# A change to a kernel

A Trainium2 kernel in raw Bass. Each change is traced through the code before it is run; then its result is given, and at the end why.

## The inputs

From the reference program:

~~~python
D_MODEL = 1024
BATCH = 1
SEQ = 256
DEPTH = 2
N_A = DEPTH // 2
N_B = DEPTH - N_A
CONV_W = 3
HEAD_DIM = 64
N_HEADS = D_MODEL // HEAD_DIM
N_KV_HEADS = 4
GROUP = N_HEADS // N_KV_HEADS
WINDOW = 128
BLOCK = 128
ROT_DIM = HEAD_DIM // 4
ROPE_THETA = 500000.0
D_FF = ((8 * D_MODEL // 3 + 255) // 256) * 256
EPS = 1e-6
NEG = -1e30
DEPTH_2 = 1
MLA_HEADS = 8
Q_LORA_RANK = 256
KV_LORA_RANK = 128
QK_NOPE_DIM = 64
QK_ROPE_DIM = 32
V_HEAD_DIM = 64
MLA_SCALE = (QK_NOPE_DIM + QK_ROPE_DIM) ** -0.5
Q_BLOCK = 128
RET_HEADS = 8
RET_HEAD_DIM = 64
RET_CHUNK = 128
D_MIX = MLA_HEADS * V_HEAD_DIM + RET_HEADS * RET_HEAD_DIM
D_FF_2 = 2816
ROPE_THETA_2 = 10000.0
IN_SIZES = (Q_LORA_RANK, KV_LORA_RANK, QK_ROPE_DIM,
            RET_HEADS * RET_HEAD_DIM, RET_HEADS * RET_HEAD_DIM,
            RET_HEADS * RET_HEAD_DIM, RET_HEADS * RET_HEAD_DIM)
D_IN = sum(IN_SIZES)
SPLIT_POINTS = tuple(int(s) for s in np.cumsum(IN_SIZES)[:-1])
_drawn_inputs = setup_inputs
def setup_inputs(seed=0):
    out = dict(first_inputs(seed))
    for name, value in second_inputs(seed + 1).items():
        if name != "x":
            out[name + "_2"] = value
    return out
def setup_inputs(seed=0):
    import zlib
    import numpy as np
    out = dict(_drawn_inputs(seed))
    spreads = {}
    factors = {'b_sinks': 4.022,
     'ffn1_norm_2': 8.0,
     'mix_norm_2': 7.213,
     'q_norm_2': 8.0,
     'kv_norm_2': 8.0,
     'ffn2_norm_2': 23.341}
    for name, (base, spread) in spreads.items():
        noise = np.random.default_rng([zlib.crc32(name.encode()), seed]).standard_normal(out[name].shape)
        drawn = base * np.exp(spread * noise) if base else spread * noise
        out[name] = __import__('jax').numpy.asarray(drawn.astype(out[name].dtype))
    for name, factor in factors.items():
        out[name] = (out[name] * factor).astype(out[name].dtype)
    return out
~~~

## The kernel

This version passes the check below. Parts that the changes do not touch are left out, as marked.

~~~python
import math
from contextlib import ExitStack
import numpy as np
import concourse.bass as bass
from concourse import mybir
F32 = mybir.dt.float32
F32R = mybir.dt.float32r
BF16 = mybir.dt.bfloat16
I32 = mybir.dt.int32
ALU = mybir.AluOpType
ACT = mybir.ActivationFunctionType
AX = mybir.AxisListType
P = 128
D = 1024
KT = D // P
SEQ = 256
EPS = 1e-6
NEG = -1e30
HEADS, KV_HEADS, HD = 16, 4, 64
PAIRS = HEADS // 2
ROT_HALF = 8
MLA_HEADS, NOPE, PE_DIM, QK = 8, 64, 32, 96
Q_RANK, KV_RANK = 256, 128
LATENT = Q_RANK + KV_RANK + PE_DIM
RET_HEADS, RHALF = 8, 32
MLA_SCALE = QK ** -0.5
CHUNK = 1024
RING = 12
RAW = 4
EARLY = 4
class Phase:
    def __init__(self, mixer, index, first_chunk, first_block):
        self.mixer, self.index = mixer, index
        self.nb, self.cols, self.kd = (8, 384, 1) if mixer else (11, 512, 2)
        self.cg = KT * self.cols // CHUNK
        self.first_chunk, self.first_block = first_chunk, first_block
        self.chunks = self.nb * (self.cg + self.kd)
    def g_chunk(self, b):
        return self.first_chunk + b * self.cg + max(b - 1, 0) * self.kd
    def d_chunk(self, b):
        return self.first_chunk + min(b + 2, self.nb) * self.cg + b * self.kd
FIRST = KT * 384 // CHUNK
MIX = Phase(True, 0, -FIRST, 0)
FFN1 = Phase(False, 1, MIX.first_chunk + MIX.chunks, MIX.nb)
B_FIRST = FFN1.first_chunk + FFN1.chunks
B_WO = B_FIRST + 12
FFN2 = Phase(False, 3, B_WO + 8, FFN1.first_block + FFN1.nb)
FFN3 = Phase(False, 4, FFN2.first_chunk + FFN2.chunks, FFN2.first_block + FFN2.nb)
C_FIRST = FFN3.first_chunk + FFN3.chunks
C_X = [C_FIRST, C_FIRST + 4, C_FIRST + 8, C_FIRST + 15, C_FIRST + 19]
C_U = C_FIRST + 12
C_WO = C_X[4] + 4
FFN4 = Phase(False, 6, C_WO + 8, FFN3.first_block + FFN3.nb)
N_CHUNKS = FFN4.first_chunk + FFN4.chunks
B_INDEX, C_INDEX, LAST = 2, 5, 7
POST_NORMS = 4
GAIN = {0: 0, 1: 8, 2: 16, "q": 24, 3: 32, 4: 40, 5: 48, 6: 56}
GAIN_LAT = 64
CONV = 67
FEATS = CONV + 24
C_ID, C_FEATS = 0, 128
C_ROPE = C_FEATS + FEATS
C_MASK = C_ROPE + 32
C_INV = C_MASK + 2 * P
C_REL = C_INV + 32
C_HALF = C_REL + 4 * P
CONSTS = C_HALF + 2
# ... lines 68 to 75 stand in the diff
def heads_of(n):
    a, b = n // 3, n % 3
    return (0, a, 0, 4, 1) if b == 0 else (1, a, 2 * (b - 1), 2, 2)
def exps_until(n, p):
    return 2 * sum(heads_of(i)[3] for i in range(n)) + (p + 1) * heads_of(n)[3]
def columns(n, p):
    t, a, first, count, _ = heads_of(n)
    return slice(8 * a + 4 * p + first, 8 * a + 4 * p + first + count)
def walk_prep(step, t, phase):
    step("turn", t, phase)
    step("parts", t, phase)
def split(step, c):
    step("high", c)
    step("low", c)
def refill(step, freed, n=None):
# ... lines 91 to 130 stand in the diff
    step("D", 1, 0, shift)
    step("T", 1, 1, shift)
# ... lines 133 to 146 stand in the diff
        freed += [*range(g + 2, g + ph.cg), ph.d_chunk(b - 1)]
    else:
        step("R", g + 1, ph.cg - 1, shift)
    step("T", 1, b, shift)
    if b < ph.nb - 2:
        step("R", ph.d_chunk(b - 1), ph.kd, shift)
    step("Y", 1, b, shift)
def walk_last_follower(ph, step, freed):
    b = ph.nb - 1
    g = ph.g_chunk(b)
    early = 0 if ph.mixer else 2
    step("R", g, early, 0)
    step("G", 1, b, 0)
    step("turn", 0, ph.index + 1)
    step("D", 1, b - 1, 0)
    step("parts", 0, ph.index + 1)
    freed += [*range(g + early, g + ph.cg), *range(ph.d_chunk(b - 1), ph.d_chunk(b - 1) + ph.kd)]
    step("T", 1, b, 0)
    if ph.mixer:
        step("Y", 1, b, 0)
    refill(step, freed, 2 if ph.mixer else 3)
def last_product(ph, step, freed):
    step("D", 1, ph.nb - 1, 0)
    step("tail", 1, ph.index)
    freed += range(ph.d_chunk(ph.nb - 1), ph.d_chunk(ph.nb - 1) + ph.kd)
def walk_mixer(ph, step, freed):
    for s in range(ph.nb):
        walk_block_step(ph, s, 0, step, freed)
    step("D", 0, ph.nb - 1, 0)
    step("tail", 0, ph.index)
    step("join", 0, ph.index)
    walk_last_follower(ph, step, freed)
def walk_ffn_step(ph, s, shift, step, freed, open_end=None):
    step("G", 0, s, shift)
    if s == 0:
        if open_end:
            open_end()
            step("T", 0, 0, shift)
            refill(step, freed, 1)
            step("join", 1, ph.index - 1)
            refill(step, freed, 2)
        else:
            walk_prep(step, 1, ph.index)
            step("T", 0, 0, shift)
            refill(step, freed)
        return
    if s == 1 and open_end:
        walk_prep(step, 1, ph.index)
    step("V", 0, s, shift)
    if s >= 2:
        step("T", 1, s - 2, shift)
    step("D", 0, s - 1, shift)
    refill(step, freed)
    walk_ffn_follower(ph, s - 1, shift, step)
def walk_ffn_follower(ph, b, shift, step):
    g, first, last = ph.g_chunk(b), b == 0, b == ph.nb - 1
    early = 2 if first else 3
    step("R", g, early, shift)
    step("G", 1, b, shift)
    if not last:
        step("V", 1, b, shift)
        step("T", 0, b + 1, shift)
    step("R", g + early, ph.cg - early, shift)
    if not first:
        step("D", 1, b - 1, shift)
    if not first and not last:
        step("R", ph.d_chunk(b - 1), ph.kd, shift)
def walk_ffn(eng, ph, step, trips, freed, open_end=None):
# ... lines 215 to 217 left out
    with eng.Fori(0, trips) as turn:
        for s in range(3, 3 + per):
            walk_ffn_step(ph, s, turn, step, freed)
# ... lines 221 to 223 left out
    if ph is FFN4:
        step("T", 1, last - 1, 0)
        walk_ffn_follower(ph, last, 0, step)
        step("T", 1, last, 0)
        step("D", 0, last, 0)
        step("D", 1, last, 0)
        step("finish",)
        return
    step("D", 0, last, 0)
    step("tail", 0, ph.index)
    step("join", 0, ph.index)
    step("T", 1, last - 1, 0)
# ... lines 236 to 318 left out
    for kt in range(3, 6):
# ... lines 320 to 327 left out
    for kt in range(6, 8):
# ... lines 329 to 344 left out
    for kt in range(5, 7):
# ... lines 346 to 428 left out
    refill(step, freed, 1)
    project(4, 1, 3)
    step("decay", 6)
    step("RPV", 0)
    step("RS", 1)
    step("RM", 1)
    step("decay", 7)
    refill(step, freed, 1)
    output(0, 0)
    step("RPV", 1)
    step("RS", 2)
    step("gate", 1)
    step("SQ", 0)
    step("RM", 2)
    refill(step, freed, 1)
    output(0, 1)
    step("MAT", 1)
    step("RPV", 2)
    step("RS", 3)
    step("RM", 3)
    refill(step, freed, 1)
    step("silu",)
    output(0, 2)
    step("VAR", 0)
    step("GNvar", 0)
    step("RPV", 3)
    refill(step, freed, 1)
    step("SQ", 1)
    output(0, 3)
    step("GNout", 0)
    step("VAR", 1)
    step("GNvar", 1)
    output(1, 0)
    step("GNout", 1)
    refill(step, freed, 1)
    output(1, 1)
    step("GT", 0)
    step("RY", 0)
    output(1, 2)
    step("RL", 0)
    step("GT", 1)
    step("RY", 1)
    output(1, 3)
    step("RL", 1)
    refill(step, freed, 4)
    for kt in range(4, 8):
        output(0, kt)
    step("tail", 0, C_INDEX)
    step("join", 0, C_INDEX)
    for kt in range(4, 6):
        output(1, kt)
    refill(step, freed, 1)
    walk_prep(step, 0, C_INDEX + 1)
    for kt in range(6, 8):
        output(1, kt)
    step("tail", 1, C_INDEX)
    step("join", 1, C_INDEX)
    refill(step, freed, 2)
# ... lines 487 to 509 stand in the diff
    def end_of_attention():
        step("O", 1, KT - 1)
        freed.append(B_WO + KT - 1)
        step("tail", 1, B_INDEX)
    walk_ffn(eng, FFN1, lambda *a: step(*a, ph=FFN1), 4, freed, lambda: end_of(MIX))
    walk_attention(lambda *a: step(*a, ph=None), freed, lambda: end_of(FFN1))
    walk_ffn(eng, FFN2, lambda *a: step(*a, ph=FFN2), 4, freed, end_of_attention)
    walk_ffn(eng, FFN3, lambda *a: step(*a, ph=FFN3), 4, freed, lambda: end_of(FFN2))
    walk_latent(lambda *a: step(*a, ph=None), freed, lambda: end_of(FFN3))
    walk_ffn(eng, FFN4, lambda *a: step(*a, ph=FFN4), 3, freed)
def two_pi_parts():
    parts, rest = [], 2 * math.pi
    for _ in range(5):
        unit = 2.0 ** (math.floor(math.log2(rest)) - 6)
        parts.append(math.floor(rest / unit) * unit)
        rest -= parts[-1]
    return parts
def build(nc, x_in, x_turned, stream, consts_in, table_in, pos_in, posts_in, out):
    with ExitStack() as ctx:
        def sem(name):
            return ctx.enter_context(nc.semaphore(name))
        def rows2(name):
            return [sem(f"{name}{t}") for t in range(2)]
        at = [(nc.sbuf_base + 63) // 64 * 64]
        def place(name, shape, dt, offset=None):
            size = int(np.prod(shape[1:])) * (2 if dt == BF16 else 4)
            if offset is None:
                offset = at[0]
                at[0] += (size + 63) // 64 * 64
            assert offset + size <= nc.sbuf_usable_end, (name, offset + size)
            return nc.alloc_sbuf_tensor_at(name, shape, dt, offset=offset)
        raw = place("raw", [P, RAW * CHUNK], F32)
        w_high_at = at[0]
        w_high = place("w_high", [P, RING * CHUNK], F32R)
        w_low = place("w_low", [P, RING * CHUNK], F32R)
        xTh = [place(f"xTh{t}", [P, KT, P], F32R) for t in range(2)]
        xt_at = at[0]
        xTl = [place(f"xTl{t}", [P, KT, P], F32R) for t in range(2)]
        xt = [place(f"xt{t}", [P, D], F32, xt_at + 4 * D * t) for t in range(2)]
        h = [place(f"h{t}", [P, D], F32) for t in range(2)]
        post = place("post", [P, D], F32)
        junk = [place(f"junk{t}", [P, D], BF16) for t in range(2)]
        consts = place("consts", [P, CONSTS], F32)
        table = place("table", [P, TAB], F32)
        stat = place("stat", [P, 64], F32)
        pos_i = place("pos_i", [P, 2], I32)
        trig = place("trig", [P, 8, 64], F32)
        decay_t = place("decay_t", [P, 8, 16], F32)
        mx = [place(f"mx{t}", [P, 16], F32) for t in range(2)]
        negm = [place(f"negm{t}", [P, 16], F32) for t in range(2)]
        lsum = [place(f"lsum{t}", [P, 16], F32) for t in range(2)]
        lrec = [place(f"lrec{t}", [P, 16], F32) for t in range(2)]
        gn = [place(f"gn{i}", [P, 4, 8], F32) for i in range(2)]
        nsink = place("nsink", [P, 16], F32)
        at[0] += (w_high_at - at[0]) % 512
        actT_at = at[0]
        aTh = [place(f"aTh{t}", [P, 2, P], F32R) for t in range(2)]
# ... lines 567 to 570 left out
        hg = [place(f"hg{t}", [P, D], F32) for t in range(2)]
# ... lines 572 to 645 left out
        pD = [ctx.enter_context(nc.psum_tensor(f"pD{t}", [P, D], F32)) for t in range(2)]
# ... lines 647 to 711 left out
        def gate_bank(ph, t, b):
            return pD[t][:, 512:D] if ph.mixer and b == 0 else pG[t][:]
# ... lines 714 to 751 left out
        def _(sp):
            def start(ph):
# ... lines 754 to 761 left out
                sp.dma_start(xt[0][:, 512:D], x_turned[0, :, 512:D]).then_inc(xt_right, 16)
# ... lines 763 to 783 left out
            def low(c, ph):
                load_behind(c, 0)
            def refill(first, n, shift, ph):
                for c in range(first + RING, first + RING + n):
                    if c < N_CHUNKS:
                        load_behind(c, shift)
# ... lines 790 to 798 left out
            steps = dict(start=start, low=low, R=refill, V=V, finish=finish)
            walk(sp, lambda name, *a, ph=None: steps[name](*a, ph) if name in steps else None)
        @block.gpsimd
        def _(pool):
# ... lines 803 to 806 left out
                pool.wait_ge(pool_chain, links[0])
            def start(ph):
                link(pool.memset(half_neg, -0.5))
                link(pool.memset(one_neg, -1.0))
                for i in range(3):
                    pool.memset(cv[i][:, 0:2], 0.0).then_inc(halo_zero, 1)
            def load_tables():
                pool.wait_ge(w_split, TABLES_AFTER)
                pool.dma_start(table[:], table_in).then_inc(tables_loaded, 16)
                pool.dma_start(consts[:, C_ROPE:CONSTS], consts_in[:, C_ROPE:CONSTS]).then_inc(tables_loaded, 16)
                pool.dma_start(pos_i[:], pos_in).then_inc(tables_loaded, 16)
                pool.dma_start(post[:], posts_in[0].partition_broadcast(P)).then_inc(post_loaded, 16)
            def tables():
                pool.wait_ge(tables_loaded, 48)
                link(pool.tensor_copy(pos_f, pos_i[:]))
                for t in range(2):
                    link(pool.tensor_scalar(ang[:, 32 * t:32 * t + 32], inv_freq, pos_f[:, t:t + 1], None, ALU.mult))
                magic = 1.5 * 2.0 ** 23
                for unit in (4096.0, 1.0):
                    link(pool.tensor_scalar(kang, ang, 1.0 / (unit * 2 * math.pi), magic, ALU.mult, ALU.add))
                    link(pool.tensor_scalar(kang, kang, magic, None, ALU.subtract))
                    for part in two_pi_parts():
                        link(pool.tensor_scalar(tang, kang, -part * unit, None, ALU.mult))
                        link(pool.tensor_tensor(ang, ang, tang, ALU.add))
                link(pool.tensor_scalar(cang, ang, math.pi / 2, None, ALU.add))
                link(pool.tensor_scalar(tang, cang, math.pi, -2 * math.pi, ALU.is_gt, ALU.mult))
                link(pool.tensor_tensor(cang, cang, tang, ALU.add))
                link(pool.tensor_scalar(cang, cang, 3.1415925, -3.1415925, ALU.min, ALU.max))
                pool.tensor_scalar(ang, ang, 3.1415925, -3.1415925, ALU.min, ALU.max).then_inc(angles_ready, 1)
                dec = table[:, T_DECAY:T_DECAY + 16]
                link(pool.tensor_scalar(lg_r2, dec, -1.0, 0.0, ALU.mult, ALU.max))
                link(pool.tensor_scalar(lg_ax, dec, 0.0, None, ALU.max))
                pool.tensor_tensor(lg_ax, lg_ax, lg_r2, ALU.add).then_inc(angles_ready, 1)
            def log_decays():
                pool.wait_ge(e_ready, 1)
                link(pool.tensor_scalar(lg_s, lg_e, 2.0, None, ALU.add))
                link(pool.tensor_tensor(lg_s, lg_s, one_neg, ALU.pow))
                link(pool.tensor_tensor(lg_s, lg_s, lg_e, ALU.mult))
                link(pool.tensor_tensor(lg_z, lg_s, lg_s, ALU.mult))
                link(pool.tensor_scalar(lg_p, lg_z, 1.0 / 17, 1.0 / 15, ALU.mult, ALU.add))
                for n in (13, 11, 9, 7, 5, 3, 1):
                    link(pool.tensor_tensor(lg_p, lg_p, lg_z, ALU.mult))
                    link(pool.tensor_scalar(lg_p, lg_p, 1.0 / n, None, ALU.add))
                link(pool.tensor_tensor(lg_p, lg_p, lg_s, ALU.mult))
                link(pool.tensor_scalar(lg_p, lg_p, 2.0, None, ALU.mult))
                link(pool.tensor_tensor(lg_p, lg_p, lg_r2, ALU.add))
                pool.tensor_scalar(lg, lg_p, -1.0, None, ALU.mult).then_inc(lg_ready, 1)
            def low_right(t, high, low, number):
                pool.wait_ge(xh_ready[t], 2 * number + 2)
                pool.tensor_tensor(low[t][:, 4:8, :].rearrange("p k r -> p (k r)"), hg[t][:, 512:1024],
                                   high[t][:, 4:8, :].rearrange("p k r -> p (k r)").bitcast(F32),
                                   ALU.subtract).then_inc(xT_right[t], 1)
            def second(t, ph):
                low_right(t, x2h, x2l, x_number(B_INDEX, 1))
            def root(t, p):
                pool.wait_ge(ss_ready[t], 2 * (p + 1))
                link(pool.tensor_scalar(ms[t], ss[t][:, 0:1], ss[t][:, 1:2], EPS, ALU.add, ALU.add))
                pool.tensor_tensor(rr[t], ms[t], half_neg[:, 0:1], ALU.pow).then_inc(r_ready[t], 1)
            def norm(t, ph):
                root(t, 0)
            def parts(t, p, ph):
                low_right(t, xTh, xTl, x_number(p))
                if p > 0:
                    root(t, p)
                if t == 1 and p == 0:
                    load_tables()
                    tables()
                if t == 1 and p == B_INDEX + 1:
                    log_decays()
            def tail(t, k, ph):
                if k < POST_NORMS:
                    pool.wait_ge(pss_ready[t], 2 * (k + 1))
                    link(pool.tensor_scalar(pms[t], pss[t][:, 0:1], pss[t][:, 1:2], EPS, ALU.add, ALU.add))
                    pool.tensor_tensor(prr[t], pms[t], half_neg[:, 0:1], ALU.pow).then_inc(pr_ready[t], 1)
                    if t == 1:
                        pool.wait_ge(h_ready[0], 2 * (k + 1))
                        pool.wait_ge(h_ready[1], 2 * (k + 1))
                        pool.dma_start(post[:], posts_in[k + 1].partition_broadcast(P)).then_inc(post_loaded, 16)
            def rope(t, part, ph):
                if t == 0 and part == 0:
                    return
                pool.wait_ge(qkv_ready[t], 2 + part)
                n = 8 if part else 12
                qk = qkv[t][:, (1024 if part else 256):(1536 if part else 1024)].rearrange("p (a f) -> p a f", f=HD)
                a, b = qk[:, :, 0:ROT_HALF], qk[:, :, ROT_HALF:2 * ROT_HALF]
                co, si = (rope1[:, t, i, :].unsqueeze(1).broadcast_to([P, n, ROT_HALF]) for i in range(2))
                tmp = [x[:, 0:n, :] for x in rtmp]
                pool.wait_ge(rope_done, 2 * (2 * part + t))
                pool.tensor_tensor(tmp[0], a, co, ALU.mult)
                pool.tensor_tensor(tmp[1], b, si, ALU.mult)
                pool.tensor_tensor(tmp[2], b, co, ALU.mult)
                link(pool.tensor_tensor(tmp[3], a, si, ALU.mult))
                pool.tensor_tensor(a, tmp[0], tmp[1], ALU.subtract).then_inc(rope_done, 1)
                pool.tensor_tensor(b, tmp[2], tmp[3], ALU.add).then_inc(rope_done, 1)
            def S(n, ph):
                for p in range(2):
                    if n == 0:
                        pool.wait_ge(tables_loaded, 48)
                    else:
                        pool.wait_ge(p_ready, exps_until(n - 1, p))
                    _, _, _, count, keys = heads_of(n)
                    pool.tensor_copy(unit(sm, n, p, 1)[:, :, P * keys:P * keys + 1],
                                     table[:, T_SINK:T_SINK + 16][:, columns(n, p)].unsqueeze(2)).then_inc(sink_set, 1)
            def LAT(t, ph):
                pool.wait_ge(lat_ss, 2 * t + 2)
                link(pool.tensor_scalar(lms[t][:, 0:1], lss[t][:, 0:1], 1.0 / Q_RANK, EPS, ALU.mult, ALU.add))
                link(pool.tensor_scalar(lms[t][:, 1:2], lss[t][:, 1:2], 1.0 / KV_RANK, EPS, ALU.mult, ALU.add))
                pool.tensor_tensor(lrr[t], lms[t], half_neg[:, 0:2], ALU.pow).then_inc(lr_ready, 1)
            def VC(t, ph):
                pool.wait_ge(vm_ready, t + 1)
                z = rv[t][:].rearrange("p (a f) -> p a f", f=HD)
                pool.tensor_tensor(z, z, gn[t][:, 0, :].unsqueeze(2).broadcast_to([P, RET_HEADS, HD]), ALU.subtract).then_inc(vc_ready, 1)
            def decay(hd, ph):
                pool.wait_ge(dm_exp, 3 * (hd + 1))
                pool.tensor_tensor(dm[hd][:, P:2 * P], dm[hd][:, P:2 * P], dtmp[hd % 2][:], ALU.mult).then_inc(dm_ready, 1)
            def GNvar(part, ph):
                g = gn[part]
                pool.wait_ge(gn_var, part + 1)
                pool.tensor_tensor(g[:, 3, :], g[:, 2, :], half_neg, ALU.pow).then_inc(gn_r, 1)
            def finish(ph):
                def weighted(t, cols):
                    return pool.tensor_tensor(hg[t][:, cols], h[t][:, cols], post[:, cols], ALU.mult)
                pool.wait_ge(post_loaded, 16 * (POST_NORMS + 1))
                pool.wait_ge(end_m, 1)
                pool.tensor_tensor(rr[0], ms[0], half_neg[:, 0:1], ALU.pow).then_inc(end_r, 1)
                pool.wait_ge(h_ready[1], 2 * FFN4.index + 1)
                weighted(1, slice(0, 512)).then_inc(end_w, 1)
                pool.wait_ge(end_m, 2)
                pool.tensor_tensor(rr[1], ms[1], half_neg[:, 0:1], ALU.pow).then_inc(end_r, 1)
            steps = {f.__name__: f for f in (start, parts, norm, second, finish, tail, rope, S, LAT, VC, decay, GNvar)}
            in_loop = ("G", "D", "T", "Y", "R")
            def step(name, *args, ph=None):
                if name in steps:
                    steps[name](*args, ph)
            walk(NoLoop(), lambda name, *a, ph=None: None if name in in_loop else step(name, *a, ph=ph))
        @block.scalar
        def _(sc):
# ... lines 944 to 952 left out
            def refill(first, n, shift, ph):
                for c in range(first + RING, first + RING + n):
                    if c < N_CHUNKS:
                        split_high(c + shift * RING, c, shift)
# ... lines 957 to 961 left out
            def high(c, ph):
                split_high(c, c, 0)
            def square(t, p, half):
# ... lines 965 to 969 left out
                sc.activation(junk[t][:, cols], h[t][:, cols], ACT.Square, scale=D ** -0.5,
                              accum_out=ss[t][:, half:half + 1]).then_inc(ss_ready[t], 1)
            def high_parts(t, high, n):
                for half in range(2):
                    sc.wait_ge(hg_ready[t], n + half + 1)
                    sc.activation(high[t][:, 4 * half:4 * half + 4, :].rearrange("p k r -> p (k r)"),
                                  hg[t][:, 512 * half:512 * half + 512], ACT.Copy).then_inc(xh_ready[t], 1)
            def norm(t, ph):
                square(t, 0, 0)
                square(t, 0, 1)
            def turn(t, p, ph):
                if p > 0:
                    square(t, p, 0)
            def parts(t, p, ph):
# ... lines 984 to 990 left out
            def finish(ph):
# ... lines 992 to 996 left out
                sc.activation(junk[1][:, third], h[1][:, third], ACT.Square, scale=D ** -0.5,
                              accum_out=ss[1][:, 1:2]).then_inc(ss_ready[1], 1)
                sc.wait_ge(h_ready[1], 2 * (LAST - 1) + 3)
                sc.activation(junk[1][:, fourth], h[1][:, fourth], ACT.Square, scale=D ** -0.5,
# ... lines 1001 to 1009 left out
            def tail(t, k, ph):
                if k < POST_NORMS:
                    for half in range(2):
                        branch_done(sc, t, k, half)
                        cols = slice(512 * half, 512 * half + 512)
                        sc.activation(junk[t][:, cols], pD[t][:, cols], ACT.Square, scale=D ** -0.5,
                                      accum_out=pss[t][:, half:half + 1]).then_inc(pss_ready[t], 1)
            def G(t, b, shift, ph):
# ... lines 1018 to 1020 left out
                elif ph.mixer and b == 0:
# ... lines 1022 to 1026 left out
                sc.activation(gate[t][:], gate_bank(ph, t, b)[:, 0:256], ACT.Copy if ph.mixer else ACT.Silu,
                              scale=rr[t]).then_inc(gate_ready[t], 1)
            def T(t, b, shift, ph):
                if ph.mixer:
# ... lines 1031 to 1042 left out
                else:
                    if t == 1 and b:
                        sc.wait_ge(w_freed, freed_by(ph, b - 1, True) + shift * RING)
                    if turned_by_pe(ph, t, b):
                        sc.wait_ge(actT_psum[t], MIX.nb + network(ph) + 1)
# ... lines 1048 to 1054 left out
            def Y(t, b, shift, ph):
# ... lines 1056 to 1069 left out
            def E(n, ph):
                t, count = heads_of(n)[0], heads_of(n)[3]
                for p in range(2):
# ... lines 1073 to 1076 left out
                    first = columns(n, p).start
                    for x in range(count):
                        sc.activation(unit(pr, n, p, 1)[:, x, :], unit(sm, n, p, 1)[:, x, :], ACT.Exp,
                                      bias=negm[t][:, first + x:first + x + 1],
                                      accum_out=lsum[t][:, first + x:first + x + 1]).then_inc(p_ready, 1)
# ... lines 1082 to 1180 left out
            steps = dict(start=start, exp_table=exp_table, high=high, R=refill, turn=turn, parts=parts, norm=norm, second=second, finish=finish,
                         tail=tail, G=G, T=T, Y=Y, proj=proj, QKT=QKT, E=E, PT=PT, AT=AT, X=X, LAT=LAT, U=U, MT=MT, ME=ME, MPT=MPT, RT=RT, decay=decay, gate=gate_r, silu=silu, MAT=MAT, SQ=SQ, RY=RY)
            walk(sc, lambda name, *a, ph=None: steps[name](*a, ph) if name in steps else None)
        @block.vector
        def _(ve):
# ... lines 1186 to 1195 left out
            def refill(first, n, shift, ph):
                for c in range(first + RING, first + RING + n):
                    if c < N_CHUNKS:
                        split_low(c + shift * RING, c)
# ... lines 1200 to 1205 left out
            def low(c, ph):
# ... lines 1207 to 1215 left out
            def low_left(t, high, low, number):
                ve.wait_ge(xh_ready[t], 2 * number + 1)
                ve.tensor_tensor(low[t][:, 0:4, :].rearrange("p k r -> p (k r)"), hg[t][:, 0:512],
                                 high[t][:, 0:4, :].rearrange("p k r -> p (k r)").bitcast(F32),
                                 ALU.subtract).then_inc(xT_left[t], 1)
            def turn(t, p, ph):
# ... lines 1222 to 1229 left out
            def parts(t, p, ph):
# ... lines 1231 to 1285 left out
            def G(t, b, shift, ph):
                n = ph.first_block + b + 1 + shift * (RING // (ph.cg + ph.kd))
                ve.wait_ge(gate_ready[t], n)
                if ph.mixer:
# ... lines 1290 to 1300 left out
            def T(t, b, shift, ph):
                n = ph.first_block + b + 1 + shift * (RING // (ph.cg + ph.kd))
                if ph.mixer:
# ... lines 1304 to 1317 left out
            def Y(t, b, shift, ph):
# ... lines 1319 to 1458 left out
                ve.tensor_tensor(gated, gated, r, ALU.mult).then_inc(gs_ready, 1)
            def RY(t, ph):
                ve.wait_ge(catT_psum[t], 1)
                ve.wait_ge(ros_ready, 2)
                ve.tensor_tensor(yo[t][:].rearrange("p (i r) -> p i r", i=4), roS[:, :, P * t:P * (t + 1)],
                                 pG[t][:].rearrange("p (i r) -> p i r", i=4), ALU.mult).then_inc(yo_ready, 1)
            def MAT(t, ph):
                ve.wait_ge(cath_ready[t], 1)
                ve.tensor_tensor(xTl[t][:, 0:4, :].rearrange("p k r -> p (k r)"), pD[t][:, 512:1024],
                                 xTh[t][:, 0:4, :].rearrange("p k r -> p (k r)").bitcast(F32), ALU.subtract).then_inc(catT_ready[t], 1)
            def RL(t, ph):
                ve.wait_ge(cath_ready[t], 2)
                ve.tensor_tensor(xTl[t][:, 4:8, :].rearrange("p k r -> p (k r)"), yo[t][:],
                                 xTh[t][:, 4:8, :].rearrange("p k r -> p (k r)").bitcast(F32), ALU.subtract).then_inc(catT_ready[t], 1)
            steps = dict(start=start, low=low, R=refill, turn=turn, parts=parts, second=second, finish=finish, tail=tail, join=join, G=G, V=V, T=T, Y=Y,
                         rope=rope, QKT=QKT, S=S, N=N, AT=AT, LAT=LAT, U=U, RROPE=RROPE, RSUM=RSUM, MT=MT, MS=MS, MN=MN, VC=VC, RT=RT, RM=RM, GNvar=GNvar, GNout=GNout,
                         MAT=MAT, RY=RY, RL=RL)
            walk(ve, lambda name, *a, ph=None: steps[name](*a, ph) if name in steps else None)
        @block.tensor
        def _(pe):
            def three_passes(dst, ah, al, where, n, start, stop):
                hi, lo = w_high[:, where:where + n], w_low[:, where:where + n]
                pe.matmul(dst, ah, hi, start=start, stop=False)
                pe.matmul(dst, ah, lo, start=False, stop=False)
                return pe.matmul(dst, al, hi, start=False, stop=stop)
            def turned(dst, src):
                return pe.transpose(dst, src, ident)
            def start(ph):
                pe.wait_ge(warm_ready, 1)
                for _ in range(WARM_UPS):
                    pe.matmul(pD[1][:, 0:512], warm[:, 0:P], warm[:], start=True, stop=True)
                pe.wait_ge(ident_loaded, 16)
            def first(t, ph):
                for kt in range(KT):
                    if kt % 4 == 0:
                        pe.wait_ge(hg_ready[t], kt // 4 + 1)
                    if t == 0:
                        for i in range((kt * MIX.cols + CHUNK - 1) // CHUNK, ((kt + 1) * MIX.cols - 1) // CHUNK + 1):
                            pe.wait_ge(first_loaded[i], 16)
                    mm = pe.matmul(gate_bank(MIX, t, 0)[:, 0:MIX.cols], hg[t][:, kt * P:(kt + 1) * P],
                                   first_w[:, kt * MIX.cols:(kt + 1) * MIX.cols], start=kt == 0, stop=kt == KT - 1)
                mm.then_inc(first_done1 if t else g_done0, 1)
            def turn(t, p, ph):
                if p == 0:
                    return
                for kt in range(KT):
                    if kt % 4 == 0:
                        pe.wait_ge(h_ready[t], 2 * (p - 1) + kt // 4 + 1)
                    mm = turned((pG, pT)[kt // 4][t][:, kt % 4 * P:(kt % 4 + 1) * P], h[t][:, kt * P:(kt + 1) * P])
                    if kt % 4 == 3:
                        mm.then_inc(hT_psum[t], 1)
            def G(t, b, shift, ph):
                if ph.mixer and b == 0:
                    return
                c0 = ph.g_chunk(b)
                have = 0
                if b and not ph.mixer:
                    pe.wait_ge(act_ready[t], ph.first_block + b + shift * (RING // (ph.cg + ph.kd)))
# ... lines 1517 to 1524 stand in the diff
                    mm = three_passes(pG[t][:, 0:ph.cols], xTh[t][:, kt, :], xTl[t][:, kt, :], slot(c0 + kt * ph.cols // CHUNK) + kt * ph.cols % CHUNK, ph.cols,
                                      kt == 0, kt == KT - 1)
                    have = need
                    if t == 1 and (kt + 1) * ph.cols // CHUNK > kt * ph.cols // CHUNK:
                        mm.then_inc(w_freed, 1)
                    if t == 0 and kt == KT - 1:
                        mm.then_inc(g_done0, 1)
            def turn_gated(t, b, ph):
                pe.wait_ge(act_ready[t], ph.first_block + b + 1)
                turned(pT[t][:, 0:P], gate[t][:, 0:P])
# ... lines 1535 to 1541 stand in the diff
                    turned(pT[t][:, 0:P], act[t][:, 0:P])
                    turned(pT[t][:, P:2 * P], act[t][:, P:2 * P]).then_inc(actT_psum[t], 1)
            def Dn(t, b, shift, ph):
                n = ph.first_block + b + 1 + shift * (RING // (ph.cg + ph.kd))
                pe.wait_ge(aT_ready[t], n)
                last = b == ph.nb - 1
                order = [(k, half) for k in range(ph.kd) for half in range(2)]
                if last:
                    order.sort(key=lambda x: x[1])
                ends = ph is FFN4 and last and t == 1
                for k, half in order[:2] if ends else order:
                    c = ph.d_chunk(b) + k
                    if t == 0 and (half == 0 or not last):
                        pe.wait_ge(w_split, c + 1 + shift * RING)
                    mm = three_passes(pD[t][:, 512 * half:512 * half + 512], aTh[t][:, k, :], aTl[t][:, k, :],
                                      slot(c) + 512 * half, 512, b == 0 and k == 0, last and k == ph.kd - 1)
                    if t == 1 and half == 1:
                        mm.then_inc(w_freed, 1)
                    elif last and k == ph.kd - 1:
                        mm.then_inc(d_done0 if half else d_half[t], 1)
                for quarter in (2, 3) if ends else ():
                    dst = pT[0][:, 0:256] if quarter == 3 else pD[1][:, 512:768]
                    for k in range(ph.kd):
                        mm = three_passes(dst, aTh[t][:, k, :], aTl[t][:, k, :], slot(ph.d_chunk(b) + k) + 256 * quarter, 256,
                                          quarter == 3 and k == 0, k == ph.kd - 1)
                        if quarter == 3:
                            mm.then_inc(w_freed, 1)
                        elif k == ph.kd - 1:
                            mm.then_inc(d_quarter, 1)
            def proj(j, t, c, ph):
                dst = pG[t][:] if j == 2 else pD[t][:, 512 * j:512 * j + 512]
                high, low = (x2h, x2l) if j else (xTh, xTl)
                if c % 2 == 0:
                    x_made(pe, t, x_number(B_INDEX, 1 if j else 0), (c // 2,))
                if j == 2 and c == 0:
                    x_made(pe, t, x_number(B_INDEX, 1))
                w = B_FIRST + 4 * j + c
                if t == 0:
                    pe.wait_ge(w_split, w + 1)
                for i in range(2):
                    kt = 2 * c + i
                    mm = three_passes(dst, high[t][:, kt, :], low[t][:, kt, :], slot(w) + 512 * i, 512, kt == 0, kt == KT - 1)
                if t == 1:
                    mm.then_inc(w_freed, 1)
                elif c == 3:
                    mm.then_inc(q_done0, 1)
            def QKT(t, part, ph):
                pe.wait_ge(rope_done, 2 * (2 * part + t + 1))
                if part == 0:
                    for i in range(2):
                        mm = turned(pD[t][:, P * i:P * (i + 1)], qkv[t][:, 256 + P * i:256 + P * (i + 1)])
                    mm.then_inc(qkT_psum[t], 1)
                for i in range(4):
                    first = 512 + 512 * part + P * i
                    mm = turned((pG[t][:] if part else pD[t][:, 512:1024])[:, i * P:(i + 1) * P], qkv[t][:, first:first + P])
                mm.then_inc(qkT_psum[t], 1)
            def S(n, ph):
                t, a, first, count, keys = heads_of(n)
# ... lines 1600 to 1608 left out
                for x in range(count):
                    for p in range(2):
                        part = slice(HD * p, HD * p + HD)
                        mm = pe.matmul(pT[p][:, P * keys * x:P * keys * (x + 1)], qT[t][part, 4 * a + first + x, :],
# ... lines 1613 to 1626 left out
            def PV(n, ph):
                t, a, first, count, keys = heads_of(n)
                turned_copied(n)
                for kt in range(keys):
                    for p in range(2):
                        kv = 2 * a + p
                        mm = pe.matmul(pv_bank(t, a)[HD * p:HD * p + HD, P * first:P * (first + count)],
# ... lines 1634 to 1766 left out
            def VAR(part, ph):
# ... lines 1768 to 1772 left out
                for i in range(2):
                    for t in range(2):
                        first = 8 * part + 4 * t + 2 * i
                        mm = pe.matmul(pT[0][:, first:first + 2], sq[part][:, SEQ * i + P * t:SEQ * i + P * (t + 1)], half_mean,
# ... lines 1777 to 1792 left out
            steps = dict(start=start, turn=turn, first=first, G=G, D=Dn, T=T, proj=proj, QKT=QKT, S=S, PT=PT, PV=PV, O=O, X=X, LAT=LAT_,
                         U=U, MT=MT, MS=MS, MPT=MPT, MPV=MPV, RT=RT, RS=RS, RPV=RPV, VAR=VAR, GT=GT, Oc=Oc)
            walk(pe, lambda name, *a, ph=None: steps[name](*a, ph) if name in steps else None)
class NoLoop:
    def Fori(self, first, last):
        return ExitStack()
def weight_chunks(w):
    parts = []
# ... lines 1801 to 1805 left out
    def blocks(ph, inputs, output):
        found = {}
        wide = ph.cols // len(inputs)
        for b in range(ph.nb):
# ... lines 1810 to 1812 left out
            for k in range(ph.kd):
                q = np.arange(P)
                rows = P * b + q if ph.mixer else 2 * P * b + 64 * (q % 4) + 32 * k + q // 4
                found[ph.d_chunk(b) + k] = output[rows]
        parts.extend(found[c] for c in sorted(found))
    a_in = w["a_w_in"][0]
    blocks(MIX, [a_in[:, D * i:D * (i + 1)] for i in range(3)], w["a_w_out"][0])
# ... lines 1820 to 1825 left out
    parts.extend(sliced(np.concatenate([kv[:, 256:], kv[:, :256]], axis=1)))
    order = [head_at(i, p) for i in range(PAIRS) for p in range(2)]
    q = w["b_w_q"][0].reshape(D, HEADS, HD)[:, order, :].reshape(D, D)
    for j in range(2):
        parts.extend(sliced(q[:, 512 * j:512 * j + 512]))
    parts.extend(w["b_w_o"][0].reshape(HEADS, HD, D)[order].reshape(KT, P, D))
# ... lines 1832 to 1834 left out
    parts.extend(sliced(w_in[:, 0:LATENT], 512 - LATENT))
    uq, ukv = w["w_uq_2"][0], w["w_ukv_2"][0].reshape(KV_RANK, MLA_HEADS, 2, HD)
    pad = np.zeros((P, CHUNK - uq.shape[1]), uq.dtype)
    for i in range(4):
        if i == 2:
            parts.extend(np.concatenate([uq[P * k:P * (k + 1)], pad], axis=1) for k in range(2))
            parts.append(ukv.transpose(0, 2, 1, 3).reshape(P, CHUNK))
        parts.extend(sliced(w_in[:, LATENT + 512 * i:LATENT + 512 * (i + 1)]))
    parts.extend(w["w_o_2"][0].reshape(KT, P, D))
    blocks(FFN4, [w["ffn2_w_gate_2"][0], w["ffn2_w_up_2"][0]], w["ffn2_w_down_2"][0])
    return np.ascontiguousarray(np.stack(parts))
# ... lines 1846 to 1864 left out
def kernel(**inputs):
# ... lines 1866 to 1868 left out
    def by_feature(g):
        return np.asarray(g).reshape(-1, P).T
# ... lines 1871 to 1875 left out
    arrays = {
        "x": np.ascontiguousarray(w["x"][0]),
        "x_turned": np.ascontiguousarray(w["x"][0].reshape(2, P, KT, P).transpose(0, 3, 2, 1).reshape(2, P, D)),
# ... lines 1879 to 1881 left out
        "positions": np.ascontiguousarray(w["positions_2"].reshape(2, P).T),
# ... lines 1883 to 1887 left out
    out = nc.dram_tensor("out", (SEQ, D), F32, kind="ExternalOutput").ap()
    build(nc, *args, out)
    result = run_bass_kernel_spmd(nc, [{f"in_{k}": a for k, a in arrays.items()}], core_ids=[0])
    return result.results[0]["out"].reshape(1, SEQ, D)
~~~

## The check

Each version is built for the chip and then run in the instruction-level simulator with its race detector on. The run must end, and the outputs must be finite and agree with the reference within bounds. A version can fail by a data race, a semaphore race, a deadlock, NaN or inf, wrong values, a read of memory that it has not written, or a refusal by the build. The simulator fills memory that was never written with NaN and refuses most reads of bytes that still belong to an earlier tile.

## Change 1, to the kernel above

~~~diff
--- before.py
+++ after.py
@@ -68,8 +68,7 @@
 T_SINK, T_DECAY, TAB = 0, 16, 32
 def head_at(i, p):
     return (2 * (i // 4) + p) * 4 + i % 4
-FILL = {("Y10", 2): 8, ("T", 2): 9}
-TURN_IN_PRODUCT = 2
+TURN_IN_PRODUCT = (2, 3)
 TABLES_AFTER = 24
 WARM_UPS = 11
 SETS = 6
@@ -91,40 +90,56 @@
     for _ in range(len(freed) if n is None else min(n, len(freed))):
         step("R", freed.pop(0), 1, 0)
 def walk_block_step(ph, s, shift, step, freed):
-    def fill(name):
-        if (name, s) in FILL:
-            split(step, FILL[name, s])
-    if s == 1:
-        walk_second_block(step)
+    if s < 3:
+        (walk_first_block, walk_second_block, walk_third_block)[s](lambda *a: step(*a))
+        if s == 2:
+            walk_second_follower(ph, shift, step, freed)
         return
-    if s:
-        step("G", 0, s, shift)
-    if s == 2:
-        step("T", 1, 0, shift)
-        fill("Y10")
-        step("Y", 1, 0, shift)
-    if s >= 1:
-        step("D", 0, s - 1, shift)
-    if s:
-        step("T", 0, s, shift)
-    refill(step, freed)
-    fill("T")
-    if s:
-        step("Y", 0, s, shift)
-    if s >= 1:
-        walk_follower(ph, s - 1, shift, step, freed)
+    step("G", 0, s, shift)
+    step("D", 0, s - 1, shift)
+    step("T", 0, s, shift)
+    refill(step, freed, 2 if s == 3 else None)
+    step("Y", 0, s, shift)
+    walk_follower(ph, s - 1, shift, step, freed)
+def walk_first_block(step):
+    step("turn", 0, 0)
+    step("first", 0)
+    step("parts", 0, 0)
+    step("turn", 1, 0)
+    step("first", 1)
+    split(step, 0)
+    step("norm", 0)
+    split(step, 1)
+    step("G", 0, 0, 0)
+    split(step, 2)
+    step("high", 3)
+    step("T", 0, 0, 0)
+    step("low", 3)
+    step("high", 4)
+    step("Y", 0, 0, 0)
+    step("low", 4)
+    step("high", 5)
 def walk_second_block(step):
     step("G", 0, 1, 0)
     step("low", 5)
     split(step, 6)
     step("D", 0, 0, 0)
     step("T", 0, 1, 0)
-    step("norm", 1)
     step("high", 7)
     step("Y", 0, 1, 0)
-    step("G", 1, 0, 0)
     step("low", 7)
     step("parts", 1, MIX.index)
+def walk_third_block(step):
+    step("G", 0, 2, 0)
+    step("norm", 1)
+    step("D", 0, 1, 0)
+    step("T", 0, 2, 0)
+    step("G", 1, 0, 0)
+    split(step, 8)
+    step("Y", 0, 2, 0)
+    step("T", 1, 0, 0)
+    split(step, 9)
+    step("Y", 1, 0, 0)
 def walk_second_follower(ph, shift, step, freed):
     step("G", 1, 1, shift)
     split(step, 10)
@@ -133,14 +148,18 @@
     split(step, 11)
     step("Y", 1, 1, shift)
     freed += [ph.g_chunk(1) + i for i in range(ph.cg)] + [ph.d_chunk(0)]
-    refill(step, freed, 2)
+    refill(step, freed, 1)
 def walk_follower(ph, b, shift, step, freed):
     if b == 1:
         walk_second_follower(ph, shift, step, freed)
         return
     g = ph.g_chunk(b)
-    step("R", g, 1, shift)
+    if b > 2:
+        step("R", g, 1, shift)
     step("G", 1, b, shift)
+    if b == 2:
+        refill(step, freed)
+        step("R", g, 1, shift)
     step("D", 1, b - 1, shift)
     if b == ph.nb - 2:
         step("R", g + 1, 1, shift)
@@ -487,23 +506,6 @@
 def walk(eng, step):
     freed = []
     step("start",)
-    step("turn", 0, 0)
-    step("first", 0)
-    step("parts", 0, 0)
-    step("turn", 1, 0)
-    step("first", 1)
-    split(step, 0)
-    step("norm", 0)
-    split(step, 1)
-    step("G", 0, 0, 0, ph=MIX)
-    split(step, 2)
-    step("high", 3)
-    step("T", 0, 0, 0, ph=MIX)
-    step("low", 3)
-    step("high", 4)
-    step("Y", 0, 0, 0, ph=MIX)
-    step("low", 4)
-    step("high", 5)
     walk_mixer(MIX, lambda *a: step(*a, ph=MIX), freed)
     def end_of(ph):
         last_product(ph, lambda *a: step(*a, ph=ph), freed)
@@ -1517,8 +1519,8 @@
                 for kt in range(KT):
                     if b == (1 if ph.mixer else 0) and kt % 4 == 0:
                         x_made(pe, t, x_number(ph.index), (kt // 4,))
-                    if ph.mixer and b == 1 and t == 0 and kt == TURN_IN_PRODUCT:
-                        turn_gated(0, 0, ph)
+                    if ph.mixer and b == 1 and kt == TURN_IN_PRODUCT[t]:
+                        turn_gated(t, 0, ph)
                     need = ((kt + 1) * ph.cols - 1) // CHUNK + 1
                     if need > have and t == 0:
                         pe.wait_ge(w_split, c0 + need + shift * RING)
@@ -1535,7 +1537,7 @@
                 turned(pT[t][:, P:2 * P], act[t][:, 0:P]).then_inc(actT_psum[t], 1)
             def T(t, b, shift, ph):
                 if ph.mixer:
-                    if t or b:
+                    if b:
                         turn_gated(t, b, ph)
                 elif turned_by_pe(ph, t, b):
                     pe.wait_ge(act_ready[t], ph.first_block + b + 1)
~~~

### Trace

1. The hunks in order.
 - Constants: `FILL` goes, and `TURN_IN_PRODUCT` becomes the tuple `(2, 3)`.
 - `walk_block_step`: s = 0, 1, 2 go to three fixed lists. The general path keeps s >= 3, with `refill(..., 2 if s == 3 else None)`.
 - `walk_first_block`: holds the steps that stood at the head of `walk`.
 - `walk_second_block`: loses `norm 1` and `G 1 0`.
 - `walk_third_block`: takes both, and holds `D 0 1`, `T 0 2`, splits 8 and 9, `T 1 0` and `Y 1 0`. This touches ss, ms, rr, r_ready, gate, act, pT and pD for row tile 1.
 - `walk_second_follower`: refills 1, not 2.
 - `walk_follower`: for b = 2 it refills after `G 1 2`.
 - Tensor `G`/`T`: the transposes for (1, 0) move from `T` into `G(1, 1)` at kt = 3. They touch pT[1], act_ready[1] and actT_psum[1].

2. Moved head steps: is `ph` still passed properly? `walk_mixer` receives `lambda *a: step(*a, ph=MIX)`, and the table entry is called with `lambda *a: step(*a)`, so each first-block step carries ph=MIX. `high(c, ph)`, `first(t, ph)` and `turn(t, p, ph)` accept it. For s = 0 the old body only did an empty refill. The order of the head is unchanged.

3. Chunk numbers. FIRST = 3, so g_chunk(1) = 0, d_chunk(0) = 3, g_chunk(2) = 4, d_chunk(1) = 7, g_chunk(3) = 8 and d_chunk(2) = 11. Chunks 0..7 are split by the end of the second block, 8 and 9 in the third, 10 and 11 in the follower. PE `G(0,2)` waits w_split up to 7 and `D(0,1)` waits 8. Both are met by splits 0..7, which stand ahead of those steps' partners on scalar and vector.

4. `TURN_IN_PRODUCT[t]`: t = 0 gives kt 2 as before, and t = 1 gives kt 3. `if b: turn_gated(t, b, ph)` then omits (1, 0) and (0, 0), each done exactly once inside `G(t, 1)`. Can the transposes disturb the open sum in pG[1]? Their destination is `pT[t][:, 0:P]` and `[:, P:2 * P]`, while the sum is in `pG[t]`. The Trainium skill's PSUM page confines the clearing of written-bits to the bank written, so that closes if these are separate banks; the allocation of pG and pT is in left-out lines.

5. Does `G(1, 1)` overwrite pG[1] too early, now that the act_ready[1] wait comes at kt = 3? `gate_bank(MIX, 1, 0)` is `pD[1][:, 512:D]`, so block 0 of tile 1 never used pG[1], and `turn` does nothing for p = 0. The overwrite of pD[1] comes with `D(1, 0)`, behind `pe.wait_ge(aT_ready[t], n)`.

6. What must happen for `turn_gated(1, 0)` to pass? It has `pe.wait_ge(act_ready[t], ph.first_block + b + 1)`, so act_ready[1] >= 1. The printed start of vector `G(1, 0)` is `ve.wait_ge(gate_ready[t], n)` with n = 1. gate_ready[1] is incremented by scalar's `sc.activation(gate[t][:], ..., scale=rr[t]).then_inc(gate_ready[t], 1)`. That activation reads rr[1].

7. Who writes rr[1] first? Pool's `norm(1)` calls `root(1, 0)`: `pool.wait_ge(ss_ready[t], 2 * (p + 1))`, the ms link, then `pool.tensor_tensor(rr[t], ms[t], half_neg[:, 0:1], ALU.pow).then_inc(r_ready[t], 1)`. Pool's `parts(1, 0)` does not call root, because that branch needs `p > 0`. So rr[1] exists only after Pool reaches `norm 1`.

8. Where is `norm 1` on Pool now? Pool skips G, D, T, Y and R, and has no entry for high, low or first. Its old list was start, parts 0, norm 0, norm 1, parts 1. Its new list is start, parts 0, norm 0, parts 1 (end of the second block), norm 1 (third block). The pair has swapped. Is `parts(1, 0)` free of long waits?

9. It is not. After `low_right`, the condition `t == 1 and p == 0` holds, and `load_tables()` begins with `pool.wait_ge(w_split, TABLES_AFTER)`, that is w_split >= 24. The later `norm 1` on the same in-order stream cannot issue until this wait passes.

10. How far can w_split go without rr[1]? PE's waits use `w_split, c + 1`, one count per chunk. Chunks 0..7 come before the third block. On scalar the third block runs `G 0 2`, `norm 1`, `T 0 2`, `G 1 0`, then `high 8`. On vector `G 1 0`, waiting on gate_ready[1], stands before `low 8`. Scalar `norm(1)` can raise ss_ready[1] to 2, but Pool is not there to use it. Scalar's waits for mixer block 0 are in left-out lines 1022-1026. If they include r_ready[1], scalar stops there, and w_split stays at 8 against the 24 required.

11. Suppose the splits could somehow advance: could 24 still be reached? A ring of 12 holds chunks 0..11, and reuse needs w_freed. Tile 1's first increment is in `G(1, 1)` at kt = 2, since 1152 // 1024 = 1 against 768 // 1024 = 0. At kt = 3 PE waits for act_ready[1] >= 1, which again needs gate[1]. Only one slot would be free, so at most 13 chunks could be split. The cycle stands without depending on the position of split 8:
 - Pool waits for w_split 24.
 - w_split waits for PE and scalar.
 - They wait for rr[1].
 - rr[1] waits for Pool.

12. Could tile 0 show the same? `parts(0, 0)` precedes `norm 0`, but the table branch needs t == 1, so Pool goes on. r_ready[0] arrives normally.

13. Remaining changes, briefly. The follower's refill takes one entry, chunk 0 freed, giving chunk 12. At s = 3 up to two more are taken. At b = 2, `G 1 2` precedes an emptying refill and then `R g 1`. The freed list starts as 0, 1, 2, 3: one taken, two taken, then one at b = 2, followed by chunk 4. The order stays ascending, so slots are refilled in order. `G(0, 3)` needs chunks 8..10 and `D(0, 2)` needs chunk 11, all split by then. None of this is reached.

14. Weighing. The cycle in steps 8 to 11 holds on every schedule, because it is program order on Pool. One unseen link is scalar's wait for r_ready[1]. Without it, rr[1] would be read unwritten, which is a failure of another kind. Tile 0's use of rr and the `then_inc(r_ready[t], 1)` make that wait very likely. The forecast is a hang: Pool at w_split >= 24, scalar at r_ready[1], vector at gate_ready[1], PE at act_ready[1].

Verdict before the run: it deadlocks (chance of passing: 3 in 100).

### Result

The version deadlocked.

~~~text
DeadlockException: Deadlock detected!
simulate(): machine quiescent with 62 timeline(s) still parked — deadlock:
  core 0 I-1194: parked on SemWait { wait: SyncWait { sync_type: semaphore, id: 109, ant_name: Some("w_split"), wait_mode: sem_ge_imm, wait_value: Some(24), wait_reg: None }, receive_overhead_ns: 8 }
  core 0 I-1599: parked on SemWait { wait: SyncWait { sync_type: semaphore, id: 136, ant_name: Some("r_ready1"), wait_mode: sem_ge_imm, wait_value: Some(1), wait_reg: None }, receive_overhead_ns: 8 }
  core 0 I-194: parked on SemWait { wait: SyncWait { sync_type: semaphore, id: 109, ant_name: Some("w_split"), wait_mode: sem_ge_imm, wait_value: Some(9), wait_reg: None }, receive_overhead_ns: 0 }
  core 0 I-3305: parked on SemWait { wait: SyncWait { sync_type: semaphore, id: 156, ant_name: Some("gate_ready1"), wait_mode: sem_ge_imm, wait_value: Some(1), wait_reg: None }, receive_overhead_ns: 7 }
[cut]
~~~

## Trying a fix

Steps 8 to 11 found this fault. I-1194 is parked on w_split 24, Pool's wait in `parts(1, 0)`; I-1599 on r_ready1 1, I-3305 on gate_ready1 1. I-194 waits for w_split 9, likely a consumer of chunk 8. The list is cut. Pool must run `norm 1` before `parts 1`; the second block's end suffices.

~~~diff
--- before.py
+++ after.py
@@ -129,8 +129,8 @@
     step("Y", 0, 1, 0)
     step("low", 7)
+    step("norm", 1)
     step("parts", 1, MIX.index)
 def walk_third_block(step):
     step("G", 0, 2, 0)
-    step("norm", 1)
     step("D", 0, 1, 0)
     step("T", 0, 2, 0)
~~~

Pool now makes rr[1] and raises r_ready[1] before it waits for w_split 24. The wait of `root(1, 0)` for ss_ready[1] is met by scalar's squares, also ahead of `parts 1`. The third block, the transposes inside `G(1, 1)` and the shorter refills keep their new places. Those were not run to the end, so a hidden race or ring fault is the remaining risk; the printed counts show chunks 0 to 3 freed and their slots refilled with chunks 12 to 15 in order. Chance of passing: 84 in 100.

The patched version passed the check.

The run confirms that `norm 1` ahead of `parts 1` cures the deadlock; the patched version was not run on a chip. It gives up part of the move, since scalar's `norm(1)` squares again precede its `G 0 2`. Moving `parts 1` behind `norm 1` in the third block is another place, untested. "a consumer of chunk 8" guessed at left-out lines: PE's first wait for 9 is in `G(0, 3)`, behind `G(1, 1)`, so SP is likelier.

## Why change 1 failed

Rule, from the code: a stream's wait holds everything behind it, so where the wait depends, even through other engines, on a signal that the same stream gives, that signal must come ahead of the wait. In the older kernel `norm 1` stood before `parts 1`, which protected these same lines.

A chip would hang too: the skill's debugging page names an unsatisfiable set of semaphore waits as a cause of hangs (not run).

The trace in hindsight. Steps 8 and 9 decided it, and they hold. So do the recounts: `w_split` stops at 8; `G(1, 1)` frees one slot by kt = 2 (1152 // 1024 = 1), so 12 + 1 = 13 chunks fall short of 24. Step 10 rested scalar's `r_ready[1]` wait on left-out lines; the message shows a wait on `r_ready1` at 1, though it names no engine. Step 4 left the PSUM bank separation to left-out lines, and the failing run does not settle it; the patched version keeps those transposes and passes in the simulator. Step 14's PE wait on `act_ready[1]` lies outside the printed part of the message. Step 13's refills, which the failing run did not reach, ran unchanged in the patched version.

To carry over. When steps move in a schedule that several engines walk, write out each engine's own filtered list before and after, and check that no wait with a late threshold now stands ahead of a signal which that threshold needs.
